# A change to a kernel

A Trainium2 kernel in Tile. Each change is traced through the code before it is run; then its result is given, and at the end why.

## The inputs

From the reference program:

~~~python
D_MODEL = 1024
BATCH = 1
SEQ = 1024
DEPTH = 2
DEC_BATCH = 8
DEC_SEQ = 4
PAST_LEN = 8192
PAGE_SIZE = 128
N_AB_LAYERS = (DEPTH + 1) // 2
N_C_LAYERS = DEPTH // 2
S5_WIDTH = D_MODEL // 2
S5_GROUP_CH = 16
S5_GROUPS = S5_WIDTH // S5_GROUP_CH
S5_STATE = 64
RET_HEADS = 4
RET_DK = (D_MODEL // 2) // RET_HEADS
RET_DV = RET_DK
RET_QK = RET_HEADS * RET_DK
RET_WIDTH = RET_HEADS * RET_DV
RET_CHUNK = 128
HG_EXPAND = 128
HG_HEADS = D_MODEL // HG_EXPAND
HG_DK = HG_EXPAND
HG_DV = D_MODEL // HG_HEADS
HG_QF = HG_HEADS * HG_DK
HG_WIDTH = HG_HEADS * HG_DV
HG_CHUNK = 16
D_FF = 2816
CONV_W = 3
AB_IN = S5_WIDTH + 2 * RET_QK + 2 * RET_WIDTH
C_IN = 2 * HG_QF + 2 * HG_WIDTH
NORM_EPS = 1e-6
ROPE_BASE = 10000.0
kernel_name = 'hybrid_s5_retention_hgrn2_convffn_step'
F32 = jnp.float32
~~~

The reference program's inputs, by name, type and shape:

~~~text
x_prompt: float32 [1, 1024, 1024]
x_sample: float32 [8, 4, 1024]
state_s5_re: float32 [1, 8, 32, 64]
state_s5_im: float32 [1, 8, 32, 64]
state_ret: float32 [1, 8, 4, 128, 128]
state_hgrn: float32 [1, 8, 8, 128, 128]
state_ffn_conv: float32 [2, 8, 2, 2816]
pos_sample: int32 [8]
norm_mix: float32 [2, 1024]
norm_ffn: float32 [2, 1024]
norm_final: float32 [1024]
w_in_ab: float32 [1, 1024, 2560]
s5_lam_re: float32 [1, 32, 64]
s5_lam_im: float32 [1, 32, 64]
s5_log_dt: float32 [1, 32]
s5_b_re: float32 [1, 32, 64, 16]
s5_b_im: float32 [1, 32, 64, 16]
s5_c_re: float32 [1, 32, 16, 64]
s5_c_im: float32 [1, 32, 16, 64]
s5_d: float32 [1, 32, 16]
s5_glu_w: float32 [1, 512, 512]
s5_glu_b: float32 [1, 512]
w_out_ab: float32 [1, 1024, 1024]
w_in_c: float32 [1, 1024, 4096]
hg_lb_logits: float32 [2, 1024]
hg_norm_w: float32 [1, 128]
w_out_c: float32 [1, 1024, 1024]
ffn_w_gate: float32 [2, 1024, 2816]
ffn_w_up: float32 [2, 1024, 2816]
ffn_conv_w: float32 [2, 3, 2816]
ffn_conv_b: float32 [2, 2816]
ffn_w_down: float32 [2, 2816, 1024]
~~~

## The kernel

This version passes the check below. Parts that the changes do not touch are left out, as marked.

~~~python
import math
from contextlib import ExitStack
import numpy as np
import concourse.bass as bass
import concourse.tile as tile
from concourse import mybir
from concourse._compat import with_exitstack
F32 = mybir.dt.float32
F32R = mybir.dt.float32r
I32 = mybir.dt.int32
U8 = mybir.dt.uint8
AF = mybir.ActivationFunctionType
OP = mybir.AluOpType
# ... lines 14 to 16 left out
SEQ = 1024
NB, TS = 8, 4
NS = NB * TS
NT = SEQ + NS
KD = D // 128
CH = ((0, 384), (384, 768), (768, NT))
DFF = 2816
NF = DFF // 128
GRP = 4
_CUTS = [0] + list(range(NF % GRP or GRP, NF + 1, GRP))
GROUPS = [list(range(a, b)) for a, b in zip(_CUTS, _CUTS[1:])]
RH, HH = 4, 8
SG, SH, SP, ST = 32, 16, 64, 8
NCK = SEQ // ST
EPS = 1e-6
# ... lines 32 to 42 stand in the diff
    for name, n in items:
        table[name] = (at, at + n)
        at += n
    return at
NVEC = _layout(VEC, [("nm0", 8), ("nm1", 8), ("nf0", 8), ("nf1", 8), ("nl", 8), ("glub", 4),
                     ("cw0", 3 * NF), ("cw1", 3 * NF), ("cb0", NF), ("cb1", NF), ("hgn", 1),
                     ("lb0", 8), ("lb1", 8), ("lre", SG), ("lim", SG), ("ldt", SG), ("d", SG)])
NCST = _layout(CST, [("decs", RH * NS), ("qdecs", RH * NS),
                     ("kdec", RH), ("kdecs", RH), ("inv", 1), ("sgn", 1), ("tpos", NS), ("bm", NB)])
# ... lines 52 to 59 left out
class Trunk:
    def __init__(self, ctx, tc, I, O):
        self.tc, self.nc, self.I, self.O = tc, tc.nc, I, O
# ... lines 63 to 65 left out
        self.wp = ctx.enter_context(tc.tile_pool(name="wp", bufs=2))
# ... lines 67 to 86 left out
        self.sacc = self.const.tile([128, NT], F32, name="sacc")
        self.rstd = self.const.tile([128, NT], F32, name="rstd")
    def nm(self, s):
        self.uid += 1
        return f"{s}_{self.uid}"
# ... lines 92 to 97 left out
    def row(self, s, dt=F32):
        return self.arena.tile([128, NT], dt, tag="row", name=self.nm(s))
    def acc(self):
        return self.psp.tile([128, 384], F32, tag="acc", name=self.nm("acc"), bufs=4)
    def misc(self, shape=(128, 512)):
        return self.psp.tile(list(shape), F32, tag="misc", name=self.nm("misc"), bufs=4)
    def tmp(self, s="t", dt=F32):
        return self.tp.tile([128, 384], dt, tag="tmp", name=self.nm(s))
    def recorded(self, fn):
        nc, ops = self.nc, []
        class Engine:
            def __init__(self, eng):
                self.eng = eng
            def __getattr__(self, name):
                return lambda *a, **k: ops.append(lambda: getattr(self.eng, name)(*a, **k))
# ... lines 113 to 118 left out
    def job(self, fn, ap=None, n=1024):
        self.jobs.append((fn, ap, n))
    def fetch(self, ap, n, rows=False):
        nc = self.nc
        if rows:
            hi, lo = self.row("whr", F32R), self.row("wlr", F32R)
        else:
            hi = self.wp.tile([128, 1024], F32R, tag="whi", name=self.nm("whi"))
            lo = self.wp.tile([128, 1024], F32R, tag="wlo", name=self.nm("wlo"))
        todo = []
        for c in range(0, n, 512):
            raw = self.wp.tile([128, 512], F32, tag="raw", name=self.nm("raw"))
            s = slice(c, c + 512)
            nc.sync.dma_start(raw, ap[:, s])
            def conv(raw=raw, s=s, eng=self.lo_eng):
                nc.scalar.activation(hi[:, s], raw, AF.Copy)
                eng.tensor_tensor(lo[:, s], raw, hi[:, s].bitcast(F32), OP.subtract)
            todo.append(conv)
        return (hi, lo), todo
    def at(self, dt, fn):
        self.seq += 1
        self.side.append(((self.now if self.base is None else self.base) + dt, self.seq, fn))
        self.side.sort(key=lambda x: x[:2])
# ... lines 142 to 144 left out
    def chain(self, t, steps):
        for dt, fn in steps:
            t += dt
            self.at(t, fn)
    def flush(self):
        self.run_side(None)
    def run_side(self, until):
        while self.side and (until is None or self.side[0][0] <= until):
# ... lines 153 to 155 left out
    def run_jobs(self):
# ... lines 157 to 166 left out
        def drain(todo):
            while todo:
                todo.pop(0)()
        self.begin, self.drain = begin, drain
        for i, (fn, ap, n) in enumerate(jobs):
# ... lines 172 to 174 left out
            while i not in got:
# ... lines 176 to 178 left out
            if nxt < len(wj) and not got:
                td = begin()
                for t in (0.7, 1.1):
                    self.at(t, lambda td=td: td and td.pop(0)())
            fn(w)
        self.jobs = []
    def mm1(self, ps, w, act, k, o, c0, c1, first, last):
        hi, lo = w
        ah, al = act[k]
        for p, (a, b) in enumerate(((hi, ah), (hi, al), (lo, ah))):
# ... lines 189 to 203 left out
    def split(self, src, c0, c1, pair, scale=None, defer=0.0):
        nc = self.nc
        hi, lo = pair
        h, l = hi[:, c0:c1], lo[:, c0:c1]
# ... lines 208 to 211 left out
        def rest():
            if scale is None:
                nc.vector.tensor_tensor(l, src, h.bitcast(F32), OP.subtract)
            else:
                nc.vector.scalar_tensor_tensor(l, src, scale, h.bitcast(F32), OP.mult, OP.subtract)
        self.later(defer, rest)
    def later(self, dt, fn):
        if dt:
            self.at(dt, fn)
        else:
            fn()
    def stat(self, k, src, c0, c1, eng, defer):
# ... lines 224 to 226 left out
        else:
            sq = self.tmp("sq")
            nc.scalar.activation(sq[:, :c1 - c0], src, AF.Square)
            self.later(defer, lambda: eng.tensor_tensor(self.sacc[:, c0:c1], self.sacc[:, c0:c1],
# ... lines 231 to 236 left out
    def rms1(self, ones, sq):
        nc = self.nc
        n = sq.shape[1]
# ... lines 240 to 245 left out
        return sq, self.tmp("rb")[:, :n], ps
# ... lines 247 to 255 left out
    def prep_chunk(self, k, src, c0, c1, hx, wname, eng=None):
        defer = 0.0 if eng else P["prep"]
# ... lines 258 to 261 left out
        self.stat(k, src, c0, c1, eng or self.nc.gpsimd, defer)
        if k == KD - 1 and eng is None:
            self.at(P["stats"], lambda: self.stats_done(c0, c1))
    def rnd(self, out, x, scale):
        nc = self.nc
        nc.vector.tensor_scalar(out, x, scale, MAGIC, OP.mult, OP.add)
        nc.vector.tensor_scalar(out, out, MAGIC, None, OP.subtract)
    def exp(self, out, x, n):
        nc = self.nc
        a, b, c, d = (self.tmp("ex")[:, :n] for i in range(4))
        ti = self.tmp("exi", I32)[:, :n]
        nc.vector.tensor_scalar(a, x, -87.0, 88.0, OP.max, OP.min)
        nc.vector.tensor_scalar(b, a, 1.0 / math.log(2.0), MAGIC, OP.mult, OP.add)
        nc.vector.tensor_scalar(c, b, MAGIC, None, OP.subtract)
# ... lines 276 to 282 left out
        nc.vector.tensor_scalar(ti, b.bitcast(I32), 23, None, OP.logical_shift_left)
        nc.vector.tensor_scalar(ti, ti, 127 << 23, None, OP.add)
        nc.vector.tensor_tensor(out, d, ti.bitcast(F32), OP.mult)
    def sincos(self, sin, cos, a, n):
        nc = self.nc
        k, kh, r, m = (self.tmp("sc")[:, :n] for i in range(4))
        two_pi = 2.0 * math.pi
# ... lines 290 to 293 left out
        nc.vector.tensor_tensor(k, k, kh, OP.subtract)
# ... lines 295 to 303 left out
        nc.vector.tensor_scalar(k, r, math.pi / 2, None, OP.add)
        nc.vector.tensor_scalar(m, k, math.pi, -two_pi, OP.is_gt, OP.mult)
# ... lines 306 to 310 left out
    def layer0(self):
        tc, nc, I, O = self.tc, self.nc, self.I, self.O
# ... lines 313 to 316 left out
        def start():
            self.lo_eng = nc.gpsimd
            self.tp = es.enter_context(tc.tile_pool(name="tpA", bufs=TPA))
            self.hp = es.enter_context(tc.tile_pool(name="hpA", bufs=2))
            self.s5 = es.enter_context(tc.tile_pool(name="s5p", bufs=1))
            self.cst = self.hp.tile([128, NCST], F32, name="cst", tag="cst", bufs=1)
            self.sample_setup()
        def first():
            W, xt = [], {}
            def x_in(*ks):
                for k in ks:
                    xt[k] = self.row("x0")
                    nc.sync.dma_start(xt[k], I["x"][k])
            def w_in(rt):
                hi, lo = (self.wp.tile([128, 1024], F32R, tag=t, name=self.nm(t)) for t in ("whi", "wlo"))
                W.append((hi, lo))
                for c in range(0, 1024, 512):
                    raw = self.wp.tile([128, 512], F32, tag="raw", name=self.nm("raw"))
                    nc.sync.dma_start(raw, I["w_ab"][rt][:, c:c + 512])
                    yield
                    nc.vector.tensor_copy(hi[:, c:c + 512], raw)
                    nc.gpsimd.tensor_tensor(lo[:, c:c + 512], raw, hi[:, c:c + 512].bitcast(F32), OP.subtract)
# ... lines 339 to 351 left out
            for k in range(KD):
# ... lines 353 to 363 left out
                for ci, (c0, c1) in enumerate(CH):
                    self.prep_chunk(k, xt[k][:, c0:c1], c0, c1, hx, "nm0", nc.vector if ci == 2 else nc.gpsimd)
                    play(P["set"])
# ... lines 367 to 375 left out
                c0, c1 = CH[ci]
                self.u_evac(us[t], None if i < 2 else p[:, :c1 - c0], c0, c1)
            for t in range(2):
                self.u_store(us[t], t)
            todo = self.begin()
# ... lines 381 to 406 stand in the diff
        for h in range(RH):
            R = {}
            def v_job(w, h=h, R=R):
                self.v_tile(w, hx, R)
                self.retention(h, R, yret, P["retL"] if h == RH - 1 else P["ret"])
            self.job(lambda w, R=R: self.rot_tile(w, hx, R, "q"), I["w_ab"][4 + h])
            self.job(lambda w, R=R: self.rot_tile(w, hx, R, "k"), I["w_ab"][8 + h])
            self.job(v_job, I["w_ab"][12 + h])
        es2 = ExitStack()
        gy, gs, ys, X, hn = {}, {}, {}, {}, {}
        def open2():
# ... lines 418 to 422 left out
            for h in range(RH):
                ys[4 + h] = tuple(self.pp.tile([128, NT], F32R, tag="p", name=self.nm("ys")) for _ in range(2))
                if h < RH - 1:
                    self.at(0.3 + 0.7 * h, lambda h=h: self.split(yret[h], 0, NT, ys[4 + h]))
        def open3():
# ... lines 428 to 430 left out
            for r in range(4):
                yl = self.pp.tile([128, NT], F32, tag="p", name=self.nm("yl"))
# ... lines 433 to 437 left out
                self.at(0.5 + 1.0 * r, lambda r=r, yl=yl: gelu(r, yl))
        def gelu(r, yl):
# ... lines 440 to 443 left out
            self.at(0.7, lambda: self.split(gy[r], 0, NT, gs[r]))
        for h in range(RH):
            if h == RH - 1:
                self.job(open2)
            self.job(lambda w, h=h: self.gate_tile(w, hx, yret[h], ys.get(4 + h)), I["w_ab"][16 + h])
        self.job(open3)
        def half(w, ks, mp, last):
# ... lines 451 to 457 left out
        def glu(w, mp):
            for i in range(2):
                m = 2 * mp + i
                ys[m] = tuple(self.pp.tile([128, NT], F32R, tag="p", name=self.nm("ys")) for _ in range(2))
                def evac(ci, ps, c0, c1, m=m):
                    t = self.tmp("sg")
# ... lines 464 to 468 left out
        for mp in range(4):
            self.job(lambda w, mp=mp: half(w, range(4, 8), mp, False), I["w_oab"][4 + mp])
        for mp in range(2):
            self.job(lambda w, mp=mp: glu(w, mp), I["w_glu"][mp])
        for mp in range(4):
            self.job(lambda w, mp=mp: half(w, range(4), mp, True), I["w_oab"][mp])
        self.job(lambda: es2.close())
# ... lines 476 to 499 left out
    def u_store(self, us, rt):
        nc = self.nc
        up = us[:, :SEQ].rearrange("p (j c) -> p j c", j=ST)
        d = self.uD[rt].rearrange("p (j c) -> p j c", c=136)
        sm = us[:, SEQ:].rearrange("p (t b) -> p t b", t=TS)
        for j0, o, os_ in ((0, 8, 0), (4, 0, 128)):
            nc.sync.dma_start(d[:, j0:j0 + 4, o:o + 128], up[:, j0:j0 + 4])
            nc.sync.dma_start(d[:, j0:j0 + 4, os_:os_ + NB], sm)
    def s5_setup(self):
        nc, sp = self.nc, self.s5
        n = SG
        def small(s):
            return sp.tile([128, n], F32, name=s, tag=s)
        dt, mag, ang, sn, cs = (small(s) for s in ("s_dt", "s_mag", "s_ang", "s_sn", "s_cs"))
# ... lines 514 to 517 left out
        self.exp(mag, dt, n)
        self.sincos(sn, cs, ang, n)
        self.ar = sp.tile([128, SG, 9], F32, name="ar")
        self.ai = sp.tile([128, SG, 9], F32, name="ai")
        ar, ai = self.ar, self.ai
        nc.vector.memset(ar[:, :, 0], 1.0)
# ... lines 524 to 543 stand in the diff
        ni = ai[:, :, 1]
        nc.vector.tensor_scalar(nr, ar[:, :, 1], 1.0, None, OP.subtract)
        nc.vector.tensor_tensor(den, lre, lre, OP.mult)
        nc.vector.tensor_tensor(t, lim, lim, OP.mult)
        nc.vector.tensor_tensor(den, den, t, OP.add)
        nc.vector.reciprocal(den, den)
        nc.vector.tensor_tensor(fr, nr, lre, OP.mult)
        nc.vector.tensor_tensor(t, ni, lim, OP.mult)
        nc.vector.tensor_tensor(fr, fr, t, OP.add)
        nc.vector.tensor_tensor(fr, fr, den, OP.mult)
        nc.vector.tensor_tensor(fi, ni, lre, OP.mult)
        nc.vector.tensor_tensor(t, nr, lim, OP.mult)
        nc.vector.tensor_tensor(fi, fi, t, OP.subtract)
# ... lines 557 to 572 stand in the diff
        nc.sync.dma_start(self.xs, self.I["st_s5"])
        self.zb = []
        for i in range(2):
            bz = sp.tile([128, 2, 144], F32, name=f"bz{i}")
            tz = sp.tile([128, 2, 128], F32, name=f"tz{i}")
            nc.gpsimd.memset(bz, 0.0)
            nc.gpsimd.memset(tz, 0.0)
            self.zb.append((bz, tz))
        nc.gpsimd.tensor_copy(self.sall[:, :, 0:8], self.xs)
    def u_load(self, u):
        nc = self.nc
        t = self.s5.tile([128, 4, 144], F32, tag="ush", name=self.nm("ush"), bufs=2)
# ... lines 585 to 591 left out
    def bc(self, u):
        t = self.s5.tile([128, 4, 4, SH], F32, tag="bc", name=self.nm("bc"), bufs=2)
        self.nc.sync.dma_start(t.rearrange("p a g h -> p (a g h)"), self.I["bc"][u])
        return t
    def bst(self, bc, g, n, out, f1, f2, swap):
        nc = self.nc
        x1, x2 = (1, 0) if swap else (0, 1)
        a = self.s5.tile([128, n, SH], F32, tag="ba", name=self.nm("ba"), bufs=2)
        b = self.s5.tile([128, n, SH], F32, tag="bb", name=self.nm("bb"), bufs=2)
        G = slice(g, g + n)
        l = slice(g % 4, g % 4 + n)
        nc.vector.tensor_tensor(a, bc[:, x1, l], f1[:, G, None].to_broadcast([128, n, SH]), OP.mult)
        nc.vector.tensor_tensor(b, bc[:, x2, l], f2[:, G, None].to_broadcast([128, n, SH]), OP.mult)
        if out.shape[2] == SH:
            nc.vector.tensor_tensor(out, a, b, OP.add)
        else:
            nc.vector.tensor_tensor(a, a, b, OP.add)
            nc.vector.tensor_copy(out.rearrange("p g (r h) -> p g r h", h=2 * SH)[:, :, :, 0:SH],
                                  a[:, :, None, :].to_broadcast([128, n, 4, SH]))
    def s5_x(self, u, t, dt):
        nc = self.nc
        ld = {}
        def pair(p):
            if p == 0:
                ld["bc"] = self.bc(u)
            bc = ld["bc"]
            g = 4 * u + 2 * p
            b1 = self.s5.tile([128, 2, SH], F32, tag="b1", name=self.nm("b1"), bufs=2)
            b2 = self.s5.tile([128, 2, SH], F32, tag="b2", name=self.nm("b2"), bufs=2)
            self.bst(bc, g, 2, b1, self.fr, self.fis, False)
            self.bst(bc, g, 2, b2, self.frs, self.nfi, True)
            va, vb = self.tmp("va"), self.tmp("vb")
            va4 = va[:, :256].rearrange("p (g j h) -> p g j h", g=2, h=SH)
            vb4 = vb[:, :256].rearrange("p (g j h) -> p g j h", g=2, h=SH)
            for i in range(2):
                sh = [128, ST, SH]
                nc.gpsimd.tensor_tensor(va4[:, i], b1[:, i, None, :].to_broadcast(sh),
                                        self.ar[:, g + i, 7::-1][:, :, None].to_broadcast(sh), OP.mult)
                nc.gpsimd.tensor_tensor(vb4[:, i], b2[:, i, None, :].to_broadcast(sh),
                                        self.ai[:, g + i, 7::-1][:, :, None].to_broadcast(sh), OP.mult)
            nc.gpsimd.tensor_tensor(va[:, :256], va[:, :256], vb[:, :256], OP.add)
            self.at(P["x1"], lambda: turn(p, va))
        def turn(p, va):
            if p == 0:
                ld["ut"] = self.u_load(u)
            pt = self.misc()
            vt = self.tmp("vt")
            for i in range(2):
                nc.tensor.transpose(pt[:, 128 * i:128 * i + 128], va[:, 128 * i:128 * i + 128], self.ident)
            nc.scalar.activation(vt[:, :256], pt[:, :256], AF.Copy)
            self.at(P["x2"], lambda: prod(p, vt))
        def prod(p, vt):
            G = slice(4 * u + 2 * p, 4 * u + 2 * p + 2)
            ut = ld["ut"]
            px = self.misc()
            for i in range(2):
                nc.tensor.matmul(px[:, 136 * i:136 * i + 136], vt[:, 128 * i:128 * i + 128],
                                 ut[:, 2 * p + i, 8:144], start=True, stop=True)
            pv = px[:, :272].rearrange("p (g c) -> p g c", g=2)
            nc.scalar.activation(self.sall[:, G, 9:137], pv[:, :, 0:128], AF.Copy)
# ... lines 652 to 686 stand in the diff
        def pair(p):
            if p == 0:
                ld["bc"] = self.bc(u)
# ... lines 690 to 695 stand in the diff
                nc.gpsimd.tensor_scalar(bc[:, 3], bc[:, 3], -1.0, None, OP.mult)
            ca, cb = self.tmp("ca"), self.tmp("cb")
            ca3 = ca[:, :320].rearrange("p (g c) -> p g c", g=2)
            nc.gpsimd.memset(ca3[:, :, 0:16], 0.0)
            cb3 = cb[:, :288].rearrange("p (g c) -> p g c", g=2)
            for i in range(2):
                sh = [128, 9, SH]
# ... lines 703 to 705 left out
                nc.gpsimd.tensor_tensor(oa, bc[:, 2, gi, None, :].to_broadcast(sh),
                                        self.ar[:, g + i, :, None].to_broadcast(sh), OP.mult)
                nc.gpsimd.tensor_tensor(ob, bc[:, 3, gi, None, :].to_broadcast(sh),
                                        self.ai[:, g + i, :, None].to_broadcast(sh), OP.mult)
            nc.gpsimd.tensor_tensor(ca3[:, :, 16:160], ca3[:, :, 16:160], cb3, OP.add)
            self.at(P["y1"], lambda: toep(p, bz3, t3, ca3))
        def toep(p, bz3, t3, ca3):
# ... lines 713 to 720 left out
            for q in range(4):
                s = slice(32 * q, 32 * q + 32)
                nc.scalar.activation(t3[s, :, 32 * q:128], p3[s, :, 0:128 - 32 * q], AF.Copy)
            self.at(P["y2"], lambda: prod(p, ca3, t3))
        def prod(p, ca3, t3):
            g = 4 * u + 2 * p
            if p == 0:
                ld["yt"] = sp.tile([128, 4, 136], F32, tag="ysh", name=self.nm("ysh"), bufs=1)
            ut, yt = ld["ut"], ld["yt"]
            py = self.misc()
            for i in range(2):
                o = 136 * i
                nc.tensor.matmul(py[:, o:o + 136], ca3[:, i, 32:160], self.sall[:, g + i, 0:136],
                                 start=True, stop=False)
                nc.tensor.matmul(py[:, o:o + 136], t3[:, i], ut[:, 2 * p + i, 0:136], start=False, stop=True)
            for i in range(2):
                nc.vector.scalar_tensor_tensor(yt[:, 2 * p + i], ut[:, 2 * p + i, 0:136], self.v("d", g + i),
                                               py[:, 136 * i:136 * i + 136], OP.mult, OP.add)
            if p == 1:
                dst = self.yD[u // 2][64 * (u % 2):64 * (u % 2) + 64].rearrange("(g h) c -> h g c", h=SH)
                for j in range(ST):
# ... lines 742 to 755 stand in the diff
        nc.vector.tensor_scalar(self.st[:, SEQ:], self.st[:, SEQ:], self.c("sgn"), None, OP.mult)
        nc.vector.tensor_tensor(self.ct, self.ct, self.rstd, OP.mult)
        nc.vector.tensor_tensor(self.st, self.st, self.rstd, OP.mult)
    def rot_tile(self, w, hx, R, name):
        nc = self.nc
        dst = self.row("qr")
        R[name] = dst
        def evac(ci, ps, c0, c1):
            n = c1 - c0
            t = self.tmp("rt")
# ... lines 766 to 770 left out
    def v_tile(self, w, hx, R):
        nc = self.nc
        vt = self.hp.tile([128, 8, 128], F32, tag="vt", name=self.nm("vt"))
        vs = self.hp.tile([NS, 128], F32, tag="vs", name=self.nm("vs"))
        R["v"], R["vs"] = vt, vs
        def evac(ci, ps, c0, c1):
            n = c1 - c0
            t = self.tmp("vf")
            nc.vector.tensor_tensor(t[:, :n], ps, self.rstd[:, c0:c1], OP.mult)
            self.at(P["vt"], lambda: tok(t, c0, c1))
        def tok(t, c0, c1):
# ... lines 782 to 785 left out
            if c1 > SEQ:
                nc.tensor.transpose(pt[0:NS, 128 * nb:128 * nb + 128], t[:, 128 * nb:128 * nb + NS], self.ident)
                nc.scalar.activation(vs, pt[0:NS, 128 * nb:128 * nb + 128], AF.Copy)
# ... lines 789 to 791 left out
    def sample_load(self, st_in):
        out = []
        for hf in range(2):
            S = self.hp.tile([128, 4, 128], F32, tag="half", name=self.nm("sst"))
# ... lines 796 to 798 left out
    def sample_setup(self):
        self.vm = self.hp.tile([64, 4, 128], F32, tag="vm", name=self.nm("vm"), bufs=1)
        self.nc.gpsimd.memset(self.vm[32:64], 0.0)
        self.ksb = []
        for i in range(2):
            ks = self.hp.tile([64, 128], F32, tag=f"ks{i}", name=self.nm("ks"), bufs=1)
# ... lines 805 to 807 left out
    def sample_k(self, ks_ps, kscale):
        ks = self.ksb[self.nks % 2]
        self.nks += 1
        self.nc.scalar.activation(ks[0:NS], ks_ps, AF.Copy, scale=kscale)
        return ks
    def sample_vm(self, vs, hf):
        sh = [NS, 4, 128]
        self.nc.gpsimd.tensor_tensor(self.vm[0:NS], vs[:, None, :].to_broadcast(sh),
                                     self.bmask[0:NS, 4 * hf:4 * hf + 4, None].to_broadcast(sh), OP.mult)
    def sample_kv(self, S, hf, ks, decay, out, qs, po):
        nc = self.nc
        for b in range(4):
            bb = 4 * hf + b
            nc.tensor.matmul(po[:, 4 * bb:4 * bb + 4], S[:, b], qs[:, 4 * bb:4 * bb + 4],
                             start=False, stop=(bb == NB - 1), skip_group_check=True)
# ... lines 823 to 830 left out
                nc.vector.scalar_tensor_tensor(S[:, b], S[:, b], decay[:, bb:bb + 1],
                                               pk[:, 128 * b:128 * b + 128], OP.mult, OP.add)
        nc.sync.dma_start(out[:, 4 * hf:4 * hf + 4], S)
    def retention(self, h, R, yret, span):
        nc = self.nc
        o = yret[h] = self.row("yr")
# ... lines 837 to 843 stand in the diff
        R["S"] = None
        st = {}
        def first(n):
            c = slice(128 * n, 128 * n + 128)
            ps = self.misc()
            nc.tensor.matmul(ps[:, 0:128], k[:, c], q[:, c], start=True, stop=True)
            nc.tensor.transpose(ps[:, 128:256], k[:, c], self.ident)
            sT = self.hp.tile([128, 128], F32, tag="sT", name=self.nm("sT"), bufs=3)
            kt = self.hp.tile([128, 128], F32, tag="kt", name=self.nm("kt"), bufs=3)
# ... lines 853 to 855 left out
            if n:
                qd = self.hp.tile([128, 128], F32, tag="qd", name=self.nm("qd"), bufs=3)
                nc.gpsimd.tensor_tensor(qd, q[:, c], qdec, OP.mult)
            st[n] = sT, kt, qd
        def second(n):
# ... lines 861 to 867 left out
            S2 = self.hp.tile([128, 128], F32, tag="S", name=self.nm("S"))
# ... lines 869 to 874 left out
            if n == SEQ // 128 - 1:
                nc.sync.dma_start(self.O["ret"][h][:, 0], S2)
        def sample0():
            st["ld"] = self.sample_load(self.I["st_ret"][h])
        def sample1():
            ps = self.misc()
            nc.tensor.matmul(ps[0:NS, 0:NS], k[:, sc], q[:, sc], start=True, stop=True)
            nc.tensor.transpose(ps[0:NS, 128:256], k[:, sc], self.ident)
            sT = self.hp.tile([128, 128], F32, tag="sT", name=self.nm("sT"), bufs=3)
            qd = self.hp.tile([128, 128], F32, tag="qd", name=self.nm("qd"), bufs=3)
            nc.vector.tensor_tensor(sT[0:NS, 0:NS], ps[0:NS, 0:NS],
                                    self.c("decs")[0:NS, NS * h:NS * h + NS], OP.mult)
            nc.gpsimd.tensor_tensor(qd[:, 0:NS], q[:, sc], self.c("qdecs")[:, NS * h:NS * h + NS], OP.mult)
            st["s"] = sT, qd, self.sample_k(ps[0:NS, 128:256], self.c("kdecs", h)[0:NS])
            self.sample_vm(vs, 0)
        def sample2():
            sT, qd, ks = st["s"]
            st["po"] = self.misc()
            nc.tensor.matmul(st["po"][:, 0:NS], vs, sT[0:NS, 0:NS], start=True, stop=False, skip_group_check=True)
            sample3(0)
            self.sample_vm(vs, 1)
        def sample3(hf):
            sT, qd, ks = st["s"]
            self.sample_kv(st["ld"][hf], hf, ks, float(gam ** TS), self.O["ret"][h][:, 1:9], qd, st["po"])
            if hf:
                nc.scalar.activation(o[:, sc], st["po"][:, 0:NS], AF.Copy)
        u = span / 10.0
        lag = 1.0 if h == RH - 1 else P["lagA"]
        for n in range(SEQ // 128):
            self.at(1.4 + u * n, lambda n=n: first(n))
            self.at(1.4 + u * n + lag, lambda n=n: second(n))
        t = 1.4 + 4.5 * u
        self.chain(t, [(0.0, sample0), (0.0, sample1), (lag, sample2), (P["kv"], lambda: sample3(1))])
        self.at(max(1.4 + 7 * u + lag, t + lag + P["kv"]) + 0.1, lambda: self.head_norm(
            o, None, *((nc.vector, 0.7) if h == RH - 1 else (nc.gpsimd,))))
    def head_norm(self, o, wcol, eng, f=1.0):
        nc = self.nc
        def squares():
            st["f"] = []
            for c0, c1 in CH:
                sq = self.tmp("nsq")[:, :c1 - c0]
# ... lines 916 to 922 left out
        def newton():
            for r in st["r"]:
                self.rms3(*r)
                eng.tensor_tensor(r[0], r[0], r[1], OP.mult)
        def scale():
            for (c0, c1), (a, b, ps) in zip(CH, st["r"]):
                oc = o[:, c0:c1]
                if wcol is None:
                    eng.tensor_tensor(oc, oc, a, OP.mult)
# ... lines 932 to 934 left out
        self.chain(0.0, [(0.0, squares), (f * P["n1"], means), (f * P["n2"], est), (f * P["n3"], newton),
                         (f * P["n4"], scale)])
    def gate_tile(self, w, hx, y, pair=None):
        nc = self.nc
        def evac(ci, ps, c0, c1):
            n = c1 - c0
            t = self.tmp("gt")
# ... lines 942 to 947 left out
    def ffn(self, l, X, hx, wname, X_dst):
        tc, nc, I, O = self.tc, self.nc, self.I, self.O
# ... lines 950 to 952 left out
        def start():
            self.tp = es.enter_context(tc.tile_pool(name=f"tpF{l}", bufs=10, reuse_waits="tile"))
            self.fp = es.enter_context(tc.tile_pool(name=f"fpF{l}", bufs=10, reuse_waits="tile"))
            self.stc = self.fp.tile([128, NF, NB, 2], F32, name=self.nm("stc"), tag="stc", bufs=1)
            self.cvo = self.fp.tile([128, NF, 18], F32, name=self.nm("cvo"), tag="cvo", bufs=1)
            nc.sync.dma_start(self.stc, I["st_conv"][l])
        self.job(start)
# ... lines 960 to 962 left out
        def gate(w, m):
            prev = [None]
            def evac(ci, ps, c0, c1):
# ... lines 966 to 975 left out
                if last:
                    e = ext[:, 2 + npr:2 + npr + 6 * NB].rearrange("p (b s) -> p b s", s=6)
# ... lines 978 to 980 left out
                    nc.gpsimd.tensor_copy(self.cvo[:, m, 0:2], ext[:, npr:npr + 2])
                    nc.gpsimd.tensor_copy(self.cvo[:, m, 2:18].rearrange("p (b s) -> p b s", s=2), e[:, :, 4:6])
                    ln = npr + 6 * NB
                prev[0] = ext
                cv = self.tmp("cv")
# ... lines 986 to 992 left out
                s = self.tmp("sl")
                nc.gpsimd.tensor_tensor(s[:, :npr], cv[:, :npr], self.rstd[:, c0:c0 + npr], OP.mult)
                if last:
                    nc.gpsimd.tensor_tensor(
                        s[:, npr:n].rearrange("p (b t) -> p b t", t=TS),
                        cv[:, 2 + npr:2 + npr + 6 * NB].rearrange("p (b s) -> p b s", s=6)[:, :, 0:4],
# ... lines 999 to 1001 left out
        def up(w, m):
            hh = self.fp.tile([128, NT], F32R, tag="hid", name=self.nm("hdh"))
            hl = self.fp.tile([128, NT], F32R, tag="hid", name=self.nm("hdl"))
# ... lines 1005 to 1011 left out
        def down(w, gi, mp):
# ... lines 1013 to 1015 left out
            for i in range(per):
                m = per * mp + i
                def evac(ci, ps, c0, c1, m=m):
                    nc.vector.tensor_tensor(X[m][:, c0:c1], ps, X[m][:, c0:c1], OP.add)
                    if fin:
                        self.prep_chunk(m, X[m][:, c0:c1], c0, c1, hn, wname)
                        if X_dst is not None and c1 == NT:
                            nc.sync.dma_start(X_dst[m], X[m])
                self.dense(w, H, evac, ks=grp, off=128 * len(grp) * i)
        def emit_down(gi):
            for mp in range(KD * len(GROUPS[gi]) // 8):
                self.job(lambda w, gi=gi, mp=mp: down(w, gi, mp),
                         I["w_dn"][l][gi][mp])
        def down_out(w):
# ... lines 1030 to 1032 left out
            def more():
                if len(W) < len(aps):
                    w, todo = self.fetch(aps[len(W)], 1024, rows=True)
                    W.append(w)
                    self.at(0.35 if len(W) == 2 else 0.8, lambda: (self.drain(todo), more()))
            more()
            T = {}
            for ci, (c0, c1) in enumerate(CH):
                n = c1 - c0
                for m in range(KD):
# ... lines 1043 to 1045 left out
                    self.mm(ps, W[m // per], H, grp, 128 * len(grp) * (m % per), c0, c1)
                    x = X[m][:, c0:c1]
                    nc.vector.tensor_tensor(x, ps[:, :n], x, OP.add)
                    self.stat(m, x, c0, c1, nc.vector if c1 == NT else nc.gpsimd, 0.0)
                    if m not in T:
                        T[m] = self.row("fy")
# ... lines 1052 to 1058 stand in the diff
                self.at(P["fin"], lambda c0=c0, c1=c1: self.stats_done(c0, c1))
                for m in range(KD):
                    self.at(P["fin"] + 0.5 + 0.25 * m, lambda m=m, out=out: out(m))
        for gi, grp in enumerate(GROUPS):
            for i, m in enumerate(grp):
                self.job(lambda w, m=m: gate(w, m), I["w_gate"][l][m])
# ... lines 1065 to 1077 stand in the diff
    def layer1(self, hx, xD):
        tc, nc, I, O = self.tc, self.nc, self.I, self.O
        es = ExitStack()
        Y = {}
        def start():
            self.lo_eng = nc.gpsimd
            self.tp = es.enter_context(tc.tile_pool(name="tpC", bufs=TPC, reuse_waits="tile"))
            self.hp = es.enter_context(tc.tile_pool(name="hpC", bufs=2, reuse_waits="tile"))
            hp = self.hp
            self.mdiag = hp.tile([128, 128], U8, tag="mdiag", name="mdiag", bufs=1)
            self.msamp = hp.tile([NS, NS], U8, tag="msamp", name="msamp", bufs=1)
            for t, n, src in ((self.mdiag, 128, I["mdiag"]), (self.msamp, NS, I["msamp"])):
                mt = self.tmp("mask")
                nc.sync.dma_start(mt[0:n, :n], src)
                nc.vector.tensor_copy(t, mt[0:n, :n])
            bm = hp.tile([128, NB], F32, tag="bmC", name="bmC", bufs=1)
            nc.sync.dma_start(bm, I["cst"][:, CST["bm"][0]:CST["bm"][1]])
            self.bmask = bm
            self.endA = hp.tile([128, 384], F32, tag="endA", name="endA", bufs=1)
            self.endB = hp.tile([128, 288], F32, tag="endB", name="endB", bufs=1)
            self.d1 = []
            for i in range(2):
                t = hp.tile([128, 384], F32, tag=f"d1{i}", name=f"d1{i}", bufs=1)
# ... lines 1101 to 1103 left out
            for i in range(2):
                t = hp.tile([128, 388], F32, tag=f"f0{i}", name=f"f0{i}", bufs=1)
# ... lines 1106 to 1113 left out
            for i in range(3):
                t = hp.tile([128, 128], F32, tag=f"sTb{i}", name=f"sTb{i}", bufs=1)
                nc.gpsimd.memset(t, 0.0)
                self.sTb.append(t)
            self.sTs = hp.tile([NS, NS], F32, tag="sTs", name="sTs", bufs=1)
# ... lines 1119 to 1122 left out
        self.job(start)
        def qtile(w, R):
            q = self.hp.tile([128, NT], F32, tag="kr", name=self.nm("hq"))
# ... lines 1126 to 1129 left out
        def ftile(w, R, h):
            R["z"] = {}
            def evac(ci, ps, c0, c1):
                z = self.tmp("hz")
# ... lines 1134 to 1138 left out
            self.hgrn(h, R, Y[h], P["hgL"] if h == HH - 1 else 9.0 if h < LAG else 12.0)
        es2 = ExitStack()
        X, hn, ys = {}, {}, {}
        def open2():
# ... lines 1143 to 1147 left out
            for h in range(HH):
                ys[h] = tuple(self.pp.tile([128, NT], F32R, tag="p", name=self.nm("ys")) for _ in range(2))
                if h < HH - 1:
                    self.at(0.2 + 0.4 * h, lambda h=h: self.split(Y[h], 0, NT, ys[h]))
        def gjob(h):
            self.job(lambda w, h=h: self.gate_tile(w, hx, Y[h], ys.get(h)), I["w_c"][24 + h])
        for h in range(HH):
            R = {}
            self.job(lambda w, R=R: qtile(w, R), I["w_c"][h])
            self.job(lambda w, R=R, h=h: ftile(w, R, h), I["w_c"][8 + h])
            self.job(lambda w, R=R: self.v_tile(w, hx, R), I["w_c"][16 + h])
            if h >= LAG:
                gjob(h - LAG)
        for h in range(HH - LAG, HH):
            if h == HH - 1:
                self.job(open2)
            gjob(h)
        for m in range(KD):
            self.job(lambda w, m=m: self.out_tile(w, ys, m, xD[m], X, hn, "nf1"),
                     I["w_oc"][m])
        self.job(lambda: es2.close())
        return X, hn
    def hg_lb(self):
        nc, hp = self.nc, self.hp
        a, b = self.v("lb0"), self.v("lb1")
        t = [hp.tile([128, 8], F32, tag=f"lbt{i}", name=f"lbt{i}", bufs=1) for i in range(4)]
        m, e0, e1, s = t
        nc.vector.tensor_tensor(m, a, b, OP.max)
        nc.vector.tensor_tensor(e0, a, m, OP.subtract)
        nc.vector.tensor_tensor(e1, b, m, OP.subtract)
# ... lines 1178 to 1183 left out
        self.lb = hp.tile([128, 8], F32, tag="lb", name="lb", bufs=1)
        self.oml = hp.tile([128, 8], F32, tag="oml", name="oml", bufs=1)
        nc.vector.tensor_tensor(s, e0, e1, OP.add)
        nc.vector.tensor_tensor(self.lb, s, e0, OP.subtract)
        nc.vector.tensor_scalar(self.oml, self.lb, -1.0, 1.0, OP.mult, OP.add)
        self.nom = hp.tile([128, 8], F32, tag="nom", name="nom", bufs=1)
        nc.vector.tensor_scalar(self.nom, self.oml, -1.0, None, OP.mult)
    def hgrn(self, h, R, o, span):
        nc, hp = self.nc, self.hp
        V, G = nc.vector, nc.gpsimd
# ... lines 1194 to 1199 left out
        def prep(ci):
# ... lines 1201 to 1212 left out
            self.chain(0.0, [(P["c1"], lambda: scans(ci, n, last)), (P["c2"], lambda: base(ci, n, np_, c0, c1)),
                             (P["c3"], lambda: levels(ci, n, np_, c0, c1)), (P["c4"], lambda: kfin(ci, n))])
        def scans(ci, n, last):
# ... lines 1216 to 1219 left out
            F, S = d["F"], d["S"] = self.tmp("hF"), self.tmp("hS")
            V.tensor_tensor_scan(F[:, :n], f0[:, :n], d1[:, :n], 0.0, OP.mult, OP.add)
            V.tensor_tensor_scan(S[:, n - 1::-1], f0[:, n:0:-1], end[:, n - 1::-1], 0.0, OP.mult, OP.add)
        def base(ci, n, np_, c0, c1):
            d = C[ci]
            k, F, S, q = d["k"], d["F"], d["S"], R["q"][:, c0:c1]
            Rc, qm, km = self.tmp("hR"), self.tmp("qm"), self.tmp("km")
# ... lines 1227 to 1230 left out
            G.tensor_tensor(qmo, qo, Fo, OP.mult)
            G.tensor_tensor(kme, ke, Se, OP.mult)
# ... lines 1233 to 1236 left out
            if n > np_:
                s = slice(np_, n)
# ... lines 1239 to 1364 left out
def _consts():
# ... lines 1366 to 1375 left out
    dq = np.stack([dec, qdec], 2).astype(np.float32)
# ... lines 1377 to 1396 left out
def _arrays(a):
    A = dict(_consts())
# ... lines 1399 to 1422 left out
    s5 = np.stack([a["state_s5_re"][0], a["state_s5_im"][0]])
# ... lines 1424 to 1447 left out
def _split_outs(r):
    y = r["y"].reshape(D, NT).T
    s5p = r["s5p"].reshape(2, SP, SG).transpose(0, 2, 1)
    s5s = r["s5s"].reshape(2, SP, SG, NB).transpose(0, 3, 2, 1)
    ret = r["ret"].transpose(2, 0, 1, 3)
# ... lines 1453 to 1460 left out
def kernel(**inputs):
# ... lines 1462 to 1464 left out
    arrays, I, O = {}, {}, {}
    for name, a in _arrays({k: np.asarray(v) for k, v in inputs.items()}).items():
        arrays[f"in_{name}_dram"] = a
        I[name] = nc.dram_tensor(f"in_{name}_dram", a.shape, mybir.dt.from_np(a.dtype), kind="ExternalInput").ap()
    for name, shape in _OUTS.items():
        O[name] = nc.dram_tensor(f"out_{name}_dram", shape, F32, kind="ExternalOutput").ap()
# ... lines 1471 to 1482 left out
~~~

## The check

Each version is built for the chip and then run in the instruction-level simulator with its race detector on. The run must end, and the outputs must be finite and agree with the reference within bounds. A version can fail by a data race, a semaphore race, a deadlock, NaN or inf, wrong values, a read of memory that it has not written, or a refusal by the build. The simulator fills memory that was never written with NaN and refuses most reads of bytes that still belong to an earlier tile. Tile gives a tile its slot at its first write; tiles of one tag take their slots in the order in which the code first writes them, while other ready work may be reordered; a deadlock over slots is found when the kernel is built. The race detector takes semaphore waits and drains, with what follows from them, as order. Queue order serves between TensorE's matmuls and transposes, except in the row-tile case below; on another engine it does not order a compute instruction's write after an earlier compute instruction's read, whatever the distance. It also counts as data races, when nothing orders them, two engines on one PSUM bank and 32-partition quadrant, reads included; two matmuls from different row tiles of one tiling mode into one bank and quadrant; and two Pool instructions in which different Q7 cores both read or both write the same 16 partitions, the cores being counted from each operand's start partition. A wait on an engine's compute instruction covers its earlier compute instructions. Most reads of SBUF or PSUM bytes last written under another tensor's name are refused, padding included.

## Change 1, to the kernel above

~~~diff
--- before.py
+++ after.py
@@ -32,11 +32,11 @@
 MAGIC = 12582912.0
 VEC = {}
 CST = {}
-TPA, TPC, LAG = 11, 24, 5
+TPA, TPC, LAG = 10, 24, 5
 P = {"stats": 1.5, "prep": 0.6, "fin": 0.8, "n1": 1.3, "n2": 0.6, "n3": 0.5, "n4": 0.6,
      "vt": 1.2, "lagA": 1.4, "lagC": 1.4, "kv": 1.3,
      "x1": 1.6, "x2": 1.4, "y1": 1.5, "y2": 1.5,
-     "x0": 1.2, "x": 1.0, "set": 3, "scan0": 6.0, "scan": 20.0, "y": 1.7, "ret": 9.0, "retL": 5.0, "hgL": 8.0,
+     "x0": 0.3, "x": 1.0, "set": 4, "y": 3.5, "ret": 9.0, "retL": 5.0, "hgL": 8.0,
      "c1": 0.6, "c2": 0.5, "c3": 0.6, "c4": 0.5, "t0": 3.4}
 def _layout(table, items):
     at = 0
@@ -381,26 +381,33 @@
             for t in (0.7, 1.1):
                 self.at(t, lambda: todo and todo.pop(0)())
             play(len(setup))
-            self.at(0.1, self.rot_tables)
+            self.rot_load()
+            self.at(2.0, self.rot_tables)
             u_work(0)
             u_work(1)
             self.u_tile(w2, hx, us[2], range(3))
             self.u_store(us[2], 2)
             u_work(2)
         def u_work(rt):
+            t = P["x0"] + P["x"] * 2 * rt - 3.0 * max(rt - 1, 0)
             for i in range(2):
-                self.s5_x(2 * rt + i, P["x0"] + P["x"] * (2 * rt + i) - 3.0 * max(rt - 1, 0), 0.5 * P["x"])
+                self.s5_x(2 * rt + i, t + P["x"] * i, 0.5 * P["x"])
+            t += 1.5 * P["x"] + P["x1"] + P["x2"] + 0.3
+            for j in range(1, 8):
+                self.at(t + 0.28 * j, lambda j=j: self.s5_within(8 * rt, 8, j))
+            if rt < 3:
+                return
+            t += 2.3
+            self.at(t, self.s5_samples)
+            for b in range(1, 16):
+                self.at(t + 0.15 * b, lambda b=b: self.s5_carry(b))
+            for u in range(8):
+                self.s5_y(u, t + 2.5 + P["y"] * u, 0.5 * P["y"])
         def u_job(w, rt):
             us = self.row("us")
             self.u_tile(w, hx, us, range(len(CH)))
             self.u_store(us, rt)
             u_work(rt)
-            if rt == 3:
-                t, n = P["scan0"], P["scan"]
-                for c in range(0, NCK, 2):
-                    self.at(t + n * c / NCK, lambda c=c: self.s5_scan(c, c + 2))
-                for u in range(8):
-                    self.s5_y(u, t + n - 0.5 + P["y"] * u, 0.5 * P["y"])
         self.job(start)
         self.job(first)
         self.job(lambda w: u_job(w, 3), I["w_ab"][3])
@@ -524,20 +531,29 @@
         nc.vector.memset(ai[:, :, 0], 0.0)
         nc.vector.tensor_tensor(ar[:, :, 1], mag, cs, OP.mult)
         nc.vector.tensor_tensor(ai[:, :, 1], mag, sn, OP.mult)
+        self.mr = sp.tile([128, SG, 8], F32, name="mr")
+        self.ms = sp.tile([128, SG, 8], F32, name="ms")
+        mr, mi = self.mr, self.ms
         ta, tb = (self.tmp("pw")[:, :4 * SG].rearrange("p (g t) -> p g t", t=4) for i in range(2))
-        k = 1
-        while k < 8:
-            xr, xi = ar[:, :, 1:k + 1], ai[:, :, 1:k + 1]
-            yr = ar[:, :, k:k + 1].to_broadcast([128, SG, k])
-            yi = ai[:, :, k:k + 1].to_broadcast([128, SG, k])
-            a, b = ta[:, :, :k], tb[:, :, :k]
-            nc.vector.tensor_tensor(a, xr, yr, OP.mult)
-            nc.vector.tensor_tensor(b, xi, yi, OP.mult)
-            nc.vector.tensor_tensor(ar[:, :, k + 1:2 * k + 1], a, b, OP.subtract)
-            nc.vector.tensor_tensor(a, xr, yi, OP.mult)
-            nc.vector.tensor_tensor(b, xi, yr, OP.mult)
-            nc.vector.tensor_tensor(ai[:, :, k + 1:2 * k + 1], a, b, OP.add)
-            k *= 2
+        def powers(pr, pi, o):
+            k = 1
+            while k < 8:
+                xr, xi = pr[:, :, o:o + k], pi[:, :, o:o + k]
+                yr = pr[:, :, o + k - 1:o + k].to_broadcast([128, SG, k])
+                yi = pi[:, :, o + k - 1:o + k].to_broadcast([128, SG, k])
+                a, b = ta[:, :, :k], tb[:, :, :k]
+                d = slice(o + k, o + 2 * k)
+                nc.vector.tensor_tensor(a, xr, yr, OP.mult)
+                nc.vector.tensor_tensor(b, xi, yi, OP.mult)
+                nc.vector.tensor_tensor(pr[:, :, d], a, b, OP.subtract)
+                nc.vector.tensor_tensor(a, xr, yi, OP.mult)
+                nc.vector.tensor_tensor(b, xi, yr, OP.mult)
+                nc.vector.tensor_tensor(pi[:, :, d], a, b, OP.add)
+                k *= 2
+        powers(ar, ai, 1)
+        nc.vector.tensor_copy(mr[:, :, 0:1], ar[:, :, 8:9])
+        nc.vector.tensor_copy(mi[:, :, 0:1], ai[:, :, 8:9])
+        powers(mr, mi, 0)
         fr = small("s_fr")
         fi = small("s_fi")
         den, nr, t = mag, sn, cs
@@ -557,16 +573,16 @@
         nc.vector.tensor_tensor(fi, fi, den, OP.mult)
         self.fr = fr
         self.fis, self.frs, self.nfi = small("s_fis"), small("s_frs"), small("s_nfi")
-        self.nai = small("s_nai")
-        self.nai4 = small("s_nai4")
+        self.si4 = small("s_si4")
         lo, hi = slice(0, 64), slice(64, 128)
         nc.vector.tensor_scalar(self.nfi, fi, -1.0, None, OP.mult)
         nc.vector.tensor_copy(self.fis[lo], self.nfi[lo])
         nc.vector.tensor_copy(self.fis[hi], fi[hi])
         nc.vector.tensor_scalar(self.frs[lo], fr[lo], -1.0, None, OP.mult)
         nc.vector.tensor_copy(self.frs[hi], fr[hi])
-        nc.vector.tensor_scalar(self.nai, ai[:, :, 8], -1.0, None, OP.mult)
-        nc.vector.tensor_scalar(self.nai4, ai[:, :, 4], -1.0, None, OP.mult)
+        nc.vector.tensor_copy(self.si4[lo], ai[lo, :, 4])
+        nc.vector.tensor_scalar(self.si4[hi], ai[hi, :, 4], -1.0, None, OP.mult)
+        nc.vector.tensor_scalar(self.ms[hi], mi[hi], -1.0, None, OP.mult)
         self.sall = sp.tile([128, SG, 137], F32, name="sall")
         self.xs = sp.tile([128, SG, NB], F32, name="s_xs")
         nc.gpsimd.memset(self.sall[:, :, 8:9], 0.0)
@@ -652,35 +668,52 @@
             nc.vector.tensor_copy(self.xs[:, G, :], pv[:, :, 128:136])
         for p in range(2):
             self.at(t + p * dt, lambda p=p: pair(p))
-    def s5_scan(self, c0, c1):
-        nc, sp = self.nc, self.s5
+    def s5_mac(self, eng, d, s, mr, ms, shape, tmp):
         lo, hi = slice(0, 64), slice(64, 128)
-        A, B, N = self.ar[:, :, 8], self.ai[:, :, 8], self.nai
-        if c0 == 0:
-            ar, ai, na = self.ar[:, :, 4:5], self.ai[:, :, 4:5], self.nai4[:, :, None]
-            s = self.sall[:, :, 0:8]
-            t2 = self.tmp("s_t2")[:, :SG * NB].rearrange("p (g b) -> p g b", b=NB)
-            sh = [64, SG, NB]
-            nc.vector.tensor_tensor(t2[hi], s[lo], ai[lo].to_broadcast(sh), OP.mult)
-            nc.vector.tensor_tensor(t2[lo], s[hi], na[hi].to_broadcast(sh), OP.mult)
-            nc.vector.tensor_tensor(self.xs, self.xs, t2, OP.add)
-            nc.vector.tensor_tensor(t2, s, ar.to_broadcast([128, SG, NB]), OP.mult)
-            nc.vector.tensor_tensor(self.xs, self.xs, t2, OP.add)
-            nc.sync.dma_start(self.O["s5s"], self.xs)
-        for c in range(c0, c1):
-            s = self.sall[:, :, 8 + c]
-            x = self.sall[:, :, 9 + c]
-            t1 = sp.tile([128, SG], F32, tag="sc_t1", name=self.nm("t1"), bufs=2)
-            t2 = sp.tile([128, SG], F32, tag="sc_t2", name=self.nm("t2"), bufs=2)
-            nc.vector.tensor_tensor(t2[hi], s[lo], B[lo], OP.mult)
-            nc.vector.tensor_tensor(t2[lo], s[hi], N[hi], OP.mult)
-            nc.vector.tensor_tensor(t1, s, A, OP.mult)
-            nc.vector.tensor_tensor(x, x, t2, OP.add)
-            nc.vector.tensor_tensor(x, x, t1, OP.add)
-        if c1 == NCK:
-            f = sp.tile([128, SG], F32, name="s_fin")
-            nc.gpsimd.tensor_copy(f, self.sall[:, :, 136])
-            nc.sync.dma_start(self.O["s5p"], f)
+        t1, t2 = tmp
+        half = [64] + shape[1:]
+        eng.tensor_tensor(t2[hi], s[lo], ms[lo].to_broadcast(half), OP.mult)
+        eng.tensor_tensor(t2[lo], s[hi], ms[hi].to_broadcast(half), OP.mult)
+        eng.tensor_tensor(t1, s, mr.to_broadcast(shape), OP.mult)
+        eng.tensor_tensor(d, d, t2, OP.add)
+        eng.tensor_tensor(d, d, t1, OP.add)
+    def s5_blocks(self, g, n):
+        return self.sall[:, g:g + n, 9:137].rearrange("p g (b j) -> p g b j", j=8)
+    def s5_samples(self):
+        sh = [128, SG, NB]
+        t = [self.tmp("s_t")[:, :SG * NB].rearrange("p (g b) -> p g b", b=NB) for i in range(2)]
+        self.s5_mac(self.nc.vector, self.xs, self.sall[:, :, 0:8], self.ar[:, :, 4:5], self.si4[:, :, None], sh, t)
+        self.nc.sync.dma_start(self.O["s5s"], self.xs)
+    def s5_within(self, g, n, j):
+        x = self.s5_blocks(g, n)
+        sh = [128, n, 16]
+        t = [self.tmp("s_t")[:, :16 * n].rearrange("p (g b) -> p g b", b=16) for i in range(2)]
+        G = slice(g, g + n)
+        self.s5_mac(self.nc.vector, x[:, :, :, j], x[:, :, :, j - 1], self.mr[:, G, 0:1], self.ms[:, G, 0:1], sh, t)
+    def s5_carry(self, b):
+        x = self.s5_blocks(0, SG)
+        t = [self.tmp("s_t")[:, :SG] for i in range(2)]
+        self.s5_mac(self.nc.vector, x[:, :, b, 7], x[:, :, b - 1, 7], self.mr[:, :, 7], self.ms[:, :, 7], [128, SG], t)
+        if b == 15:
+            f = self.s5.tile([128, SG], F32, name="s_fin", tag="s_dt")
+            self.nc.gpsimd.tensor_copy(f, self.sall[:, :, 136])
+            self.nc.sync.dma_start(self.O["s5p"], f)
+    def s5_spread(self, g, n):
+        x = self.s5_blocks(g, n)
+        t = [self.tmp("s_t")[:, :105 * n].rearrange("p (g b j) -> p g b j", b=15, j=7) for i in range(2)]
+        G = slice(g, g + n)
+        sh = [128, n, 15, 7]
+        lo, hi = slice(0, 64), slice(64, 128)
+        t1, t2 = t
+        half = [64] + sh[1:]
+        eng = self.nc.gpsimd
+        s, d = x[:, :, 0:15, 7:8], x[:, :, 1:16, 0:7]
+        mr, ms = self.mr[:, G, None, 0:7], self.ms[:, G, None, 0:7]
+        eng.tensor_tensor(t2[hi], s[lo].to_broadcast(half), ms[lo].to_broadcast(half), OP.mult)
+        eng.tensor_tensor(t2[lo], s[hi].to_broadcast(half), ms[hi].to_broadcast(half), OP.mult)
+        eng.tensor_tensor(t1, s.to_broadcast(sh), mr.to_broadcast(sh), OP.mult)
+        eng.tensor_tensor(d, d, t2, OP.add)
+        eng.tensor_tensor(d, d, t1, OP.add)
     def s5_y(self, u, t, dt):
         nc, sp = self.nc, self.s5
         ld = {}
@@ -690,6 +723,7 @@
             bc = ld["bc"]
             g = 4 * u + 2 * p
             bz3, t3 = self.zb[p]
+            self.s5_spread(g, 2)
             self.bst(bc, g, 2, bz3[:, :, 16:144], self.fr, self.fis, False)
             if p == 0:
                 nc.gpsimd.tensor_scalar(bc[:, 2], bc[:, 2], self.c("sgn"), -1.0, OP.mult, OP.mult)
@@ -742,14 +776,17 @@
                     nc.sync.dma_start(dst[:, :, 136 * j:136 * j + 136], yt[16 * j:16 * j + 16])
         for p in range(2):
             self.at(t + p * dt, lambda p=p: pair(p))
-    def rot_tables(self):
+    def rot_load(self):
         nc = self.nc
         self.ct, self.st = self.row("ct"), self.sacc
         nc.sync.dma_start(self.ct[:, :SEQ], self.I["rot"][0])
         nc.sync.dma_start(self.st[:, :SEQ], self.I["rot"][1])
-        pi, pf = self.tmp("pos_i", I32)[:, :NS], self.tmp("pos_f")[:, :NS]
-        nc.sync.dma_start(pi, self.I["pos"])
-        nc.vector.tensor_copy(pf, pi)
+        self.pos = self.tmp("pos_i", I32)[:, :NS]
+        nc.sync.dma_start(self.pos, self.I["pos"])
+    def rot_tables(self):
+        nc = self.nc
+        pf = self.tmp("pos_f")[:, :NS]
+        nc.vector.tensor_copy(pf, self.pos)
         nc.vector.tensor_tensor(pf, pf, self.c("tpos"), OP.add)
         nc.vector.tensor_scalar(pf, pf, self.c("inv"), None, OP.mult)
         self.sincos(self.st[:, SEQ:], self.ct[:, SEQ:], pf, NS)
@@ -837,7 +874,7 @@
         q, k, vt, vs = R["q"], R["k"], R["v"], R["vs"]
         self.bmask = self.c("bm")
         gam = 1.0 - 2.0 ** (-5.0 - h)
-        dq = self.hp.tile([128, 2, 128], F32, tag="dq", name=self.nm("dq"))
+        dq = self.hp.tile([128, 2, 128], F32, tag="dq", name=self.nm("dq"), bufs=1)
         nc.sync.dma_start(dq, self.I["dq"][h])
         dec, qdec = dq[:, 0], dq[:, 1]
         sc = slice(SEQ, NT)
@@ -1052,7 +1089,7 @@
                     nc.scalar.activation(T[m][:, c0:c1], x, AF.Copy, scale=self.v("nl", m))
                     self.tick(len(grp) / (2 * KD))
                 def out(m, c0=c0, c1=c1):
-                    eng = nc.gpsimd if c1 == NT and m % 3 == 2 else nc.vector
+                    eng = nc.vector if c1 == NT and m % 3 != 2 else nc.gpsimd
                     t = T[m][:, c0:c1]
                     eng.tensor_tensor(t, t, self.rstd[:, c0:c1], OP.mult)
                     (nc.scalar if c1 == NT and m % 2 else nc.sync).dma_start(O["y"][m][:, c0:c1], t)
@@ -1065,13 +1102,13 @@
                 self.job(lambda w, m=m: up(w, m), I["w_up"][l][m])
                 if i == 0 and gi:
                     emit_down(gi - 1)
+        self.job(lambda: self.at(1.5, lambda: nc.sync.dma_start(O["conv"][l], self.cvo.rearrange("p m c -> p (m c)"))))
         if wname is None:
             self.job(down_out, I["w_dn"][l][-1][0])
         else:
             emit_down(len(GROUPS) - 1)
         def end():
             self.flush()
-            nc.sync.dma_start(O["conv"][l], self.cvo.rearrange("p m c -> p (m c)"))
             es.close()
         self.job(end)
         return hn
~~~

### Trace

1. The hunks in order:
- Constants: tmp slots `TPA` 11 to 10; new values for `x0`, `set`, `y`.
- `first`/`u_work`: `rot_load` is issued at once, `rot_tables` 2.0 later; the serial scan becomes within-block, carry and spread passes.
- `s5_setup`: new tiles `mr`, `ms` [128,32,8]; `powers`; `si4` replaces `nai`, `nai4`.
- Scan functions: `s5_mac`, `s5_samples`, `s5_within`, `s5_carry`, `s5_spread`. `s_fin` takes tag `s_dt`; the tags `sc_t1`, `sc_t2` go.
- `s5_y`: calls `s5_spread(g, 2)`, on Pool.
- `rot_load`/`rot_tables` split; `self.pos` holds a tmp tile.
- `dq`: bufs 1. `out`: engine choice. `O["conv"]` DMA: moved earlier.

2. Do the powers come out right? `powers(ar, ai, 1)`: k=1 reads index 1 and writes 2; k=2 reads 1:3 with y at 2 and writes 3:5; k=4 reads 1:5 with y at 4 and writes 5:9. `powers(mr, mi, 0)` starts from `ar[:, :, 8:9]` and writes 1, 2:4, 4:8. So `mr[j]` is the chunk factor to the power j+1. `mi` is `self.ms`, and its upper half is negated only after the powers, so `ms[lo]` is +imag and `ms[hi]` is -imag. That matches the old `B[lo]` and `N[hi]`. `si4` has the same signs. Closed.

3. Is the blocked scan the same recurrence? `s5_blocks` views columns 9:137 as 16 blocks of 8. Within: j=1..7 adds m times j-1, giving local prefixes. Carry: b=1..15 adds `mr[:, :, 7]`, the eighth power, times the end of block b-1. Spread: blocks 1:16, j 0:7, add `mr[0:7]` times the corrected end of block b-1. Block 0 needs nothing, since column 8 is memset to 0. The last element is column 136, which `s_fin` copies after b=15. Values are right.

4. Does emission order hold? In `u_work(0)`, t=0.3: the last `prod` comes at 0.3+1.0+0.5+1.6+1.4=4.8, the first within at 0.3+4.8+0.28=5.38, the last at 7.06. `u_work(1)` ends its within passes at 2.3+6.76=9.06. The -3.0 in the formula and `ret` 9.0 over three jobs indicate three units a tile. `u_work(3)` then starts about 6 later: samples at 6+7.4=13.4, carries from 13.55 to 15.65, the first `s5_y` at 15.9. `u_work(2)` ends within at 3+1.3+6.76=11.06. Each stage follows its producers, so Tile's access history orders them.

5. Could the rotary split read early? `rot_load` writes `ct[:, :SEQ]`, `sacc[:, :SEQ]` and `pos`; `rot_tables` writes the sample columns 2.0 later, during the `us[2]` tile, before any `rot_tile` evac. `sacc` is overwritten 0.1 earlier than before; the u evacuations for earlier tiles precede it in the code. The lines that form `rstd` there are left out. Nothing printed breaks.

6. Do ten tmp slots suffice? At `rot_tables`, time 2.0: three `va` (from 0.8, 1.3, 1.8), one `vt`, then `pf` and four sincos tiles with `pos` already read: 9. At a steady within: up to four `va`, three `vt` and two temporaries: 9. In `s5_y`, pairs are now 1.75 apart, so one older `ca` plus `ca` and `cb` is 3, or one older plus two spread temporaries is 3. At 0.85 apart it was 5. Pressure falls by two against one slot lost. No deadlock is visible; evac lines left out could add tiles.

7. `dq` with one buffer: the last `first(7)` is at 1.4+6.3=7.7 and the next `retention` at about 9. `second` takes `sT, kt, qd` from `st`; its remaining lines are left out. Space: `mr`, `ms` add 2 KiB, while a tmp slot (1.5 KiB), a `dq` buffer (1 KiB) and the scan tiles go; it shrinks. `s_fin` in `s_dt` has an equal shape, and `dt` is long finished.

8. Vector legality of `s5_mac`: `s[lo]` with `ms[lo]`, `s[hi]` with `ms[hi]`, full with full; the two SBUF inputs always start in one quadrant. No hang of the kind the Trainium skill describes on its VectorE page. Tile's waits cover the rest; on Vector, two reads of one region are harmless here.

9. The same five instructions on Pool in `s5_spread`: is that equally safe? `eng = self.nc.gpsimd`. The Q7 cores are counted from each operand's start partition.
- Instruction 1, `eng.tensor_tensor(t2[hi], s[lo]...`: cores 0-3 read `s` on partitions 0-63 and write `t2` on 64-127.
- Instruction 2, `eng.tensor_tensor(t2[lo], s[hi]...`: cores 0-3 read `s` on 64-127 and write `t2` on 0-63.
- Instruction 3, `eng.tensor_tensor(t1, s.to_broadcast(sh)...`: cores 0-7, so cores 4-7 read `s` on 64-127.

Partitions 64-79 of the same `s` bytes are read by core 0 in instruction 2 and core 4 in instruction 3. The check counts different cores both reading the same 16 partitions as a data race unless a wait orders them.

10. Does anything order 2 before 3? Instruction 3 writes only `t1`, a fresh tmp tile, and reads `s` and `mr`. It has no RAW, WAR or WAW on instruction 2, which writes `t2[lo]`. Tile derives waits from such conflicts only, so two reads get none. A wait for `t1`'s slot concerns the earlier tenant of that slot, whose accesses precede instruction 2, so it cannot cover it. The Trainium skill's GPSIMD page says consecutive Pool instructions are not a barrier between Q7 cores. Instruction 4 reads `t2` and so waits on 1 and 2, but it comes after 3. The pair stays open in every spread call, first at u=0, p=0, g=0.

11. Other Pool use: `d` reads `t2[hi]` with cores 4-7 after cores 0-3 wrote it, a RAW that gets a wait. `s_fin` and the other printed additions on Pool use all 128 partitions, core-aligned.

12. Remaining: the conv DMA job stands after the last `up`, with a further 1.5 delay, so the `cvo` writes of the last `gate` come first; `self.flush()` precedes `es.close()`. `out` only changes engines between SBUF operands. Both close.

13. Weighed: the arithmetic, timing, slots and space hold up. The fault met is the half-partition shift moved from Vector to Pool in `s5_spread`, where cores 0-3 and cores 4-7 read `s[hi]` with no wait between. It does not depend on the schedule, since no dependency exists. The forecast is a data race report at the first `s5_spread`; the doubt left is whether some wait happens to fall between instructions 2 and 3.

Verdict before the run: it fails with a data race (chance of passing: 10 in 100).

### Result

The version passed the check.

## Why change 1 passed

A near version deadlocked:

~~~text
DeadlockException: Deadlock detected!
Tile s_fin_2107 (needed by I-2108, InstTensorCopy from kernel.py::699) is waiting for a slot of tag 's_fis' of pool 's5p' (bufs=1); all of that tag's slots are held by s_fis_166.
If the tiles on a line above must be live at the same time, raise bufs= for their tag or give some of them another tag.
  line 1516, in kernel: with tile.TileContext(nc) as tc:
~~~

From that version to this one:

~~~diff
--- before.py
+++ after.py
@@ -696,5 +696,5 @@
         self.s5_mac(self.nc.vector, x[:, :, b, 7], x[:, :, b - 1, 7], self.mr[:, :, 7], self.ms[:, :, 7], [128, SG], t)
         if b == 15:
-            f = self.s5.tile([128, SG], F32, name="s_fin", tag="s_fis")
+            f = self.s5.tile([128, SG], F32, name="s_fin", tag="s_dt")
             self.nc.gpsimd.tensor_copy(f, self.sall[:, :, 136])
             self.nc.sync.dma_start(self.O["s5p"], f)
~~~

The place that could most easily have broken is the tile for the final state. `s_fin` is written at carry b=15, before the `s5_y` work issued 0.25 later (t+2.25 against t+2.5), in a pool where each such tag has one slot.

The near version gave it `tag="s_fis"`. That slot belongs to `self.fis`, which every `s5_y` pair still reads through `self.bst(bc, g, 2, bz3[:, :, 16:144], self.fr, self.fis, False)`. The slot could not be freed before those later reads, so the copy waited for it. The message names `s_fin_2107` and the holder `s_fis_166`. The edge that closes the cycle is not named. The bytes of the later spread do not give it: the spread writes `j` 0:7 of blocks 1:16, never column 136, which `s_fin` copies. Pool order, which could hold the spreads of `s5_y` behind the copy, is possible but not shown.

`tag="s_dt"` keeps it right: the last printed reader of `dt` is `self.exp(mag, dt, n)` in setup, and the reused scratch is `den, nr, t = mag, sn, cs`, not `dt`. The shape is the same. The deciding rule, one slot held until its tile's last reader, comes from the message and the code.

The Pool read pair in `s5_spread` was not reported. Likely Tile orders it; no printed line shows how.

The trace in hindsight. Steps 9 and 10 carried the wrong forecast. The core count in step 9 is right: `s[hi].to_broadcast(half)` starts at partition 64 and `s.to_broadcast(sh)` at 0, so cores 0 and 4 read partitions 64-79. Step 10 then assumed that "Tile derives waits from such conflicts only" and closed on that absence; step 13 called it independent of the schedule, while leaving a doubt whether some wait falls between the two. Tile's stated job is all semaphores, and neither a tracker for Pool core overlaps nor its absence was checked. The printed code does not show the wait; the hazard itself remains real on trn2 where nothing orders the pair.

Step 7 reached the decisive tag in half a sentence, "`dt` is long finished", without naming its last reader or comparing a tag still read in `s5_y`. The arithmetic in steps 2 to 4, 6 and 7 recounts correctly.

To carry over. When a late tile borrows the tag of a setup tile in a one-slot pool, list every later reader of the old tile, including work queued after the borrower. Under Tile, a Pool core overlap in the code is a question about which waits it emits, not yet a certain race.
